# A change to a kernel

A Trainium2 kernel in raw Bass. Each change is traced through the code before it is run; then its result is given, and at the end why.

## The inputs

From the reference program:

~~~python
D_MODEL = 1024
BATCH = 1
SEQ = 256
DEPTH = 1
HG_HEADS = 4
HG_KDIM = 128
HG_VDIM = 128
HG_KWIDTH = HG_HEADS * HG_KDIM
HG_WIDTH = HG_HEADS * HG_VDIM
DA_HEADS = 4
DA_HEAD_DIM = 64
DA_WIDTH = DA_HEADS * 2 * DA_HEAD_DIM
MIX_WIDTH = HG_WIDTH + DA_WIDTH
IN_SIZES = (HG_KWIDTH, HG_KWIDTH, HG_WIDTH, HG_WIDTH, DA_WIDTH, DA_WIDTH, DA_WIDTH)
IN_WIDTH = sum(IN_SIZES)
D_FF = -(-8 * D_MODEL // (3 * 256)) * 256
CHUNK = 64
Q_BLOCK = 128
EPS = 1e-6
N_MOD = 6
GLA_HEADS = 4
GLA_DK = 128
GLA_DV = 256
GLA_QK = GLA_HEADS * GLA_DK
GLA_V = GLA_HEADS * GLA_DV
GLA_GATE_RANK = 16
GLA_GATE_TEMP = 16.0
RET_HEADS = 4
RET_DK = 256
RET_DV = 512
RET_QK = RET_HEADS * RET_DK
RET_V = RET_HEADS * RET_DV
ROPE_BASE = 10000.0
IN_SPLITS = (GLA_QK, GLA_QK, GLA_V, GLA_V, GLA_GATE_RANK, RET_QK, RET_QK, RET_V, RET_V, D_MODEL, D_MODEL)
D_IN = sum(IN_SPLITS)
N_GROUPS = 4
EXPERTS_PER_GROUP = 8
N_EXPERTS = N_GROUPS * EXPERTS_PER_GROUP
TOP_K_IN_GROUP = 2
EXPERT_HIDDEN = 512
def setup_inputs(seed=0):
    out = dict(first_inputs(seed))
    for name, value in second_inputs(seed + 1).items():
        if name != "x":
            out[name + "_2"] = value
    return out
def setup_inputs(seed=0):
    import zlib
    import numpy as np
    out = dict(_drawn_inputs(seed))
    spreads = {}
    factors = {'hgrn_gnorm_w': 3.169,
     'diff_lambda_k1': 5.668,
     'diff_lambda_q2': 5.68,
     'diff_subln_w': 7.13,
     'norm2_w': 5.772,
     'gla_norm_w_2': 11.398,
     'ret_norm_w_2': 11.847,
     'router_group_b_2': 9.086,
     'norm_ffn_w_2': 3.438,
     'router_expert_b_2': 8.0}
    for name, (base, spread) in spreads.items():
        noise = np.random.default_rng([zlib.crc32(name.encode()), seed]).standard_normal(out[name].shape)
        drawn = base * np.exp(spread * noise) if base else spread * noise
        out[name] = __import__('jax').numpy.asarray(drawn.astype(out[name].dtype))
    for name, factor in factors.items():
        out[name] = (out[name] * factor).astype(out[name].dtype)
    return out
~~~

## The kernel

This version passes the check below. Parts that the changes do not touch are left out, as marked.

~~~python
import numpy as np
from contextlib import ExitStack
import concourse.bass as bass
from concourse import mybir
from concourse.alu_op_type import AluOpType as ALU
F32 = mybir.dt.float32
F32R = mybir.dt.float32r
I32 = mybir.dt.int32
U32 = mybir.dt.uint32
ACT = mybir.ActivationFunctionType
AXX = mybir.AxisListType.X
P = 128
T = 256
TT = T // P
D = 1024
KC = D // P
EPS = 1e-6
HEADS = 4
# ... lines 19 to 28 left out
SLOT = KC * 256
ARENA = 23824
# ... lines 31 to 38 left out
    def wait_ge(self, sem, value):
        if value > self.met.get(sem.num, 0):
            self.eng.wait_ge(sem, value)
            self.met[sem.num] = value
# ... lines 43 to 45 left out
        self.parts, self.part, self.xo, self.step, self.evac = parts, part, xo, step, evac
# ... lines 47 to 49 left out
        rows = SLOT // cols * P
# ... lines 51 to 53 left out
        self.banks, self.freed = [], []
# ... lines 55 to 73 left out
def build(nc, a, out):
    ctx = ExitStack()
    with ctx:
        def sem(name):
            return ctx.enter_context(nc.semaphore(name))
        def sb(name, shape, dt=F32, ctx=ctx):
            return ctx.enter_context(nc.sbuf_tensor(name, shape, dt))
# ... lines 81 to 97 left out
        ident = sb("ident", [P, P])
        ones = sb("ones", [P, P])
# ... lines 100 to 102 left out
        scl = sb("scl", [P, 16])
        lamrow = sb("lamrow", [1, 4, 64])
        lams = sb("lams", [1, 8])
        chainm = sb("chainm", [P, HEADS * T])
        maskf = sb("masks", [P, (len(LEVELS) - 1) * P])
# ... lines 108 to 114 stand in the diff
        r1 = sb("r1", [P, T])
        epsc = sb("epsc", [P, 1])
        eps2 = sb("eps2", [P, 1])
# ... lines 118 to 121 left out
        bank = [ctx.enter_context(nc.psum_tensor(f"bank{i}", [P, 512], F32)) for i in range(8)]
# ... lines 123 to 125 left out
        scratch = Region(ARENA - 1024 - KC * T).take([P, KC, T])
# ... lines 127 to 133 left out
        aq, ak = (b1.take([P, HEADS, T]) for _ in range(2))
        av = b1.take([P, TT, 512])
        mixT = b1.take([P, KC, T])
        distc = b1.take([P, 384])
        class Gated:
            def __init__(self, sems, base, where, q, k, v, b, dv, escale, oT):
                self.q, self.k, self.v, self.b, self.dv, self.escale, self.oT = q, k, v, b, dv, escale, oT
                self.NV = dv // P
                self.lev = [[where.take([P, HEADS, T]) for _ in range(3)] for _ in range(2)]
# ... lines 143 to 151 stand in the diff
            def subs_done(self, li):
                return 2 * min(li, 7) + (5 if li == 8 else 0)
            def scores_done(self, li):
                return 2 * (li + 1) if li < 8 else 17
# ... lines 156 to 167 stand in the diff
        dW = [hst.take([P, 384]) for _ in range(2)]
        dWT = [hst.take([P, 384]) for _ in range(2)]
# ... lines 170 to 177 left out
        oG = outer.take([P, 8, T])
        b3 = Region(outer.at)
        gq, gk, gb = (b3.take([P, HEADS, T]) for _ in range(3))
# ... lines 181 to 184 left out
        GL = Gated(gated_sems, gated_base[1], Region(b3.at), gq, gk, gv, gb, 256, 1.0 / 16.0, oG)
# ... lines 186 to 211 left out
        ss = b5.take([P, 8])
# ... lines 213 to 239 left out
        def col(name, k=0):
            r = ROWS[name] + k
            return pcol[:, r:r + 1]
# ... lines 243 to 248 stand in the diff
        mix8 = pcol[:, ROWS["mixn"]:ROWS["mixn"] + 8]
# ... lines 250 to 252 left out
        G = [Gemm("hf", win(1), 0), Gemm("hq", win(0), 0), Gemm("aq", win(4), 0), Gemm("ak", win(5), 0),
# ... lines 254 to 276 left out
        by = {g.name: g for g in G}
        class Signals:
            pass
        S = Signals()
        S.res = sem("residual")
# ... lines 282 to 332 left out
        S.w_hi, S.w_lo, S.mm = sem("weights_hi"), sem("weights_lo"), sem("unit_multiplied")
        S.x_hi, S.x_lo = sem("x_hi"), sem("x_lo")
        S.d_ident, S.d_x, S.d_rows, S.d_lam = sem("d_ident"), sem("d_x"), sem("d_rows"), sem("d_lam")
        S.d_masks, S.d_gup, S.d_rotary, S.d_late = sem("d_masks"), sem("d_gup"), sem("d_rotary"), sem("d_late")
        LATE = 11 * 16
# ... lines 338 to 355 stand in the diff
        S.rot_v, S.rot_a, S.rot_o = (sem("rotary_" + n) for n in ("dve", "act", "pool"))
        class Lane:
            def __init__(self, sems, base):
# ... lines 359 to 361 left out
            def at(self, s, n):
                return s, self.base[s.num] + n
        R = [Lane(gated_sems, gated_base[2]), Lane(diff_sems, diff_base)]
        S.g_done = sem("gate_done")
        S.merged, S.xt2, S.xt2c = sem("merged"), sem("h_turned"), sem("h_tokens")
        S.ssq = sem("token_squares")
        S.rn_v, S.rn_a, S.rn, S.uT, S.uTa, S.uTv, S.lg, S.rw, S.rt, S.rp, S.posc, S.ex_a, S.ex_b = (
            sem("route_" + n) for n in ("norm_dve", "norm_act", "rows", "x_turned", "x_features_act",
                                        "x_features_dve", "logits", "weights", "dve", "places", "place_copy", "exp_group", "exp_second"))
        S.m_slots, S.m_ch, S.m_xa, S.m_xv, S.m_gu, S.m_h1, S.m_h2, S.m_wt, S.m_wc, S.m_cb, S.m_ht, S.m_hc, S.m_dn, S.m_yv, S.m_ya = (
            sem("moe_" + n) for n in ("slots", "chosen", "x_act", "x_dve", "gate_up", "gate", "hidden", "weights_turned",
                                      "weights_copy", "combined", "hidden_turned", "hidden_copy", "down", "y_dve", "y_act"))
        S.ov_v, S.ov_p = sem("over_dve"), sem("over_pe")
        S.acc = sem("moe_added")
        S.t_sq, S.t_sum, S.t_rms, S.t_rstd, S.t_out = (sem("last_norm_" + n) for n in ("squares", "sums", "rms", "rstd", "out"))
        stored = sem("stored")
        def tensor(e):
            w = Waits(e)
            free = {}
            def clear(b):
                if b in free:
                    w.wait_ge(*free[b])
            def spin(b, n):
# ... lines 385 to 399 stand in the diff
                w.wait_ge(S.cT, 1)
                for r in range(2):
                    w.wait_ge(*landed(f"ada{n}", r))
# ... lines 403 to 406 left out
            def ada_turn(n):
# ... lines 408 to 415 left out
            def ada(step, ns):
                for n in ns:
                    step(n)
                    yield
# ... lines 420 to 452 left out
            def gated(L, ready, values_ready):
                yield
                n = 0
                for li, m in enumerate(LEVELS):
# ... lines 457 to 460 left out
                    else:
                        w.wait_ge(*L.at(L.kmul, li))
                        w.wait_ge(*L.at(L.qmul, li))
                        _, Q, K = L.lev[li % 2]
# ... lines 465 to 478 left out
                for i, (h, c0) in enumerate((h, c0) for h in range(HEADS) for c0 in range(0, L.NV, 2)):
                    b = 4 + i % 2
                    clear(b)
                    for c in range(pairs):
                        vs = slice(h * L.dv + (c0 + c) * P, h * L.dv + (c0 + c + 1) * P)
                        e.matmul(bank[b][:, c * T:(c + 1) * T], L.v[:, 0, vs], L.A0[:, h, :], start=True, stop=False,
                                 skip_group_check=True)
                        ins = e.matmul(bank[b][:, c * T + P:(c + 1) * T], L.v[:, 1, vs], L.A1[:, h, :], start=False,
                                       stop=True, skip_group_check=True)
# ... lines 488 to 505 stand in the diff
                        w.wait_ge(S.da_c, h + 1)
                        w.wait_ge(*by["av"].freed[1])
                        WT = dWT[h % 2]
                        e.matmul(bank[7][:, 0:T], av[:, 0, h * P:(h + 1) * P], WT[:, 0:T], start=True, stop=False,
                                 skip_group_check=True)
# ... lines 511 to 524 stand in the diff
                        w.wait_ge(*by["ak"].freed[1])
                        for m in range(2):
                            clear(6 + m)
                            for j, (a0, a1) in enumerate(SPAN):
                                ins = e.matmul(bank[6 + m][:, a0:a1], aq[64 * m:64 * m + 64, h, j * P:(j + 1) * P],
# ... lines 530 to 540 stand in the diff
                    for i, x in enumerate((scratch, sq2)):
# ... lines 542 to 552 stand in the diff
                for i, h in enumerate(range(lane, HEADS, 2)):
                    clear(b0)
# ... lines 555 to 615 left out
            for k in range(KC):
# ... lines 617 to 621 left out
                free[b] = (S.hT_v if k % 2 else S.hT_a, k // 2 + 1)
# ... lines 623 to 629 stand in the diff
                    clear(5)
                    w.wait_ge(S.lam_v, 4)
                    e.matmul(bank[5][:, 0:1], ones[0:1, :], lams[0:1, 5:6], start=True, stop=True).then_inc(S.lam_p, 1)
# ... lines 633 to 636 left out
            run(gemm("hq"))
# ... lines 638 to 654 stand in the diff
            w.wait_ge(S.d_gup, 16)
            for hh in range(2):
                clear(6 + hh)
                for c in range(2):
                    h = 2 * hh + c
                    e.matmul(bank[6 + hh][:, c * T:(c + 1) * T], gup[:, h * P:(h + 1) * P], gd, start=True,
# ... lines 661 to 667 stand in the diff
                run(gemm(n))
            w.wait_ge(S.fin, KC)
# ... lines 670 to 768 left out
        def scalar(e):
# ... lines 770 to 779 left out
            def gemm(name, evac=None, before=None):
                g = by[name]
                split_to(g.unit0 + 2)
                for u in range(g.nu):
                    U = g.unit0 + u
                    split_to(U + 3 if u == g.nu - 1 else min(U + 3, g.unit0 + g.nu))
                    if u == g.nu // 2 - 1:
                        yield
                if before is not None:
                    before()
                if evac is not None:
                    evac(g)
                yield
# ... lines 793 to 818 left out
            def split_x(idx, k, src, after, shift=None):
                w.wait_ge(*after)
                if x_last(idx):
                    w.wait_ge(S.mm, x_last(idx))
                if shift is None:
                    e.activation(XH[:, k, :], src, ACT.Copy).then_inc(S.x_hi, 1)
                else:
                    e.activation(XH[:, k, :], src, ACT.Identity, bias=shift).then_inc(S.x_hi, 1)
            def squares(i, k, after):
                w.wait_ge(*after)
                e.activation(scratch[:, k, :], hT[:, k, :], ACT.Square).then_inc(S.sq, 1)
            def norm_rms(i, after):
                w.wait_ge(S.consts, 2)
                e.activation(small[:, 40:41], epsc[:, 0:1], ACT.Sqrt).then_inc(S.sqrt_table, 1)
# ... lines 833 to 840 stand in the diff
            def ada_row(n):
                w.wait_ge(S.ada_p, 2 * n + 1)
                e.activation(mrow[n % 2], bank[6 + n % 2][:, :], ACT.Copy).then_inc(S.ada_a, 1)
            def ada(ns):
                for n in ns:
                    ada_row(n)
                    yield
            def gated(L):
# ... lines 849 to 860 left out
                for i in range(HEADS):
                    w.wait_ge(*L.at(L.av, i + 1))
                    e.activation(L.oT[:, i * L.NV:i * L.NV + n, :],
                                 bank[4 + i % 2][:, 0:n * T].rearrange("p (c t) -> p c t", c=n),
                                 ACT.Copy).then_inc(L.out, 1)
                yield
# ... lines 867 to 890 stand in the diff
                        for m in range(2):
                            for j, (a0, a1) in enumerate(SPAN):
                                c = 2 * m + j
# ... lines 894 to 902 stand in the diff
                for h in range(HEADS):
                    split_x(8 + h, h, mixT[:, h, :], (S.hg_g, h + 1))
# ... lines 905 to 923 left out
            def rotate():
                for i, x in enumerate((sinT, cosT)):
                    yield
                    w.wait_ge(S.rot_v, 2 + 8 * (i + 1))
                    e.activation(x, x, ACT.Sin).then_inc(S.rot_a, 1)
                    yield
            def retention(lane):
                r = R[lane]
                b0, b1_ = 4 + 2 * lane, 5 + 2 * lane
                for i, h in enumerate(range(lane, HEADS, 2)):
                    yield
                    for n, b in enumerate((b1_, b0)):
                        w.wait_ge(*r.at(r.av, 2 * i + n + 1))
                        e.activation(oR[:, 4 * h + 2 * n:4 * h + 2 * n + 2, :],
                                     bank[b][:, :].rearrange("p (c t) -> p c t", c=2), ACT.Copy).then_inc(r.out, 1)
                    yield
                    w.wait_ge(*r.at(r.s1, i + 1))
                    w.wait_ge(S.rot_v, 28)
                    if i:
                        w.wait_ge(*r.at(r.done, 4 * i))
                        w.wait_ge(*r.at(r.s2, i))
                    e.activation(mean[lane], bank[b1_][:, 0:T], ACT.Copy, scale=1.0 / 512).then_inc(r.mean, 1)
                    w.wait_ge(*r.at(r.dev, i + 1))
                    e.activation(rot[lane], oR[:, 4 * h:4 * h + 4, :], ACT.Square).then_inc(r.sq, 1)
                    yield
                    w.wait_ge(*r.at(r.s2, i + 1))
# ... lines 950 to 959 stand in the diff
            def evac_res(c):
                def evac(g):
                    for j, b in enumerate(g.banks):
                        w.wait_ge(*g.freed[j])
# ... lines 964 to 1001 left out
            weave([gemm("aq", to_features(aq, scale=0.125)), gemm("ak", to_features(ak)), gemm("av", to_tokens(av)),
                   gemm("hv", to_tokens(hv)), gemm("hg", to_features(hg, func=ACT.Silu, after=[(S.hb, 1)])),
# ... lines 1004 to 1010 stand in the diff
# ... lines 1011 to 1015 left out
            for part, (k0, kn) in enumerate([(0, 8), (8, 8), (16, 6)]):
# ... lines 1017 to 1019 left out
# ... lines 1020 to 1031 stand in the diff
            run(gemm("gd", evac_gd))
            run(gemm("gq", to_features(gq, scale=float(P) ** -0.5)))
            for h in range(HEADS):
# ... lines 1035 to 1037 left out
                e.activation(z[:, h, :], bank[6 + h // 2][:, h % 2 * T:(h % 2 + 1) * T], ACT.Identity,
                             bias=col("gkb", h)).then_inc(S.z, 1)
            weave([gemm("gk", to_features(gk)), gemm("gv0", to_tokens(gv, 0)), gemm("gv1", to_tokens(gv, 512))]
                  + [gemm(f"rq{c}", to_features(rq, 4 * c)) for c in range(2)]
                  + [gemm(f"rk{c}", to_features(rk, 4 * c, scale=1.0 / 16.0)) for c in range(2)],
                  (-1, log_decay()), (2, gated(GL)))
# ... lines 1044 to 1050 stand in the diff
            oR_done = lambda k: (S.g_done, 4 + k // 2 + 1)
# ... lines 1052 to 1125 left out
        def vector(e):
# ... lines 1127 to 1135 left out
            def gemm(name, evac=None, before=None):
                g = by[name]
                split_to(g.unit0 + 2)
                for u in range(g.nu):
                    U = g.unit0 + u
                    split_to(U + 3 if u == g.nu - 1 else min(U + 3, g.unit0 + g.nu))
                    if u == g.nu // 2 - 1:
                        yield
                if before is not None:
                    before()
                if evac is not None:
                    evac(g)
                yield
            def split_x(idx, k, src, shift=None):
                w.wait_ge(S.x_hi, idx + 1)
                if shift is None:
                    e.tensor_tensor(XL[:, k, :], src, XH[:, k, :], ALU.subtract).then_inc(S.x_lo, 1)
# ... lines 1153 to 1168 stand in the diff
            def modulation(n):
# ... lines 1170 to 1172 left out
            def ada(ns):
                for n in ns:
                    modulation(n)
                    yield
            def gated(L, ready):
# ... lines 1178 to 1230 left out
                for li, m in enumerate(LEVELS):
                    masked(li)
                    if li + 2 < len(LEVELS):
                        decayed(li + 2)
# ... lines 1235 to 1248 stand in the diff
                        Sh, Wh = dS[h % 2], dW[h % 2]
# ... lines 1250 to 1270 left out
                        for j, (a0, a1) in enumerate(SPAN):
                            e.tensor_scalar(Wh[:, a0:a1], Sh[0][:, a0:a1], dst[:, h, 8 + j:9 + j], None,
                                            ALU.mult).then_inc(S.da_w, 1)
                            w.wait_ge(S.da_w, 4 * h + 2 * j + 1)
# ... lines 1275 to 1293 stand in the diff
                    split_x(8 + h, h, mixT[:, h, :])
# ... lines 1295 to 1383 left out
            def retention(lane):
                r, A = R[lane], AT[lane]
                b0 = 4 + 2 * lane
                for i, h in enumerate(range(lane, HEADS, 2)):
# ... lines 1388 to 1402 left out
                    for c in range(4):
                        e.scalar_tensor_tensor(out=oR[:, 4 * h + c, :], in0=oR[:, 4 * h + c, :],
                                               scalar=col("retn", 4 * h + c), in1=mean[lane], op0=ALU.mult,
                                               op1=ALU.mult).then_inc(r.done, 1)
# ... lines 1407 to 1414 stand in the diff
                                           op0=ALU.mult, op1=ALU.mult).then_inc(S.fin, 1)
                    if k % 2:
                        yield
            def gate_times(dst_, base, q0, after):
                def evac(g):
                    for s in after:
                        w.wait_ge(*s)
                    for i in range(2):
                        q = q0 + i
                        o = dst_[:, base + 2 * i:base + 2 * i + 2, :]
                        w.wait_ge(*g.freed[i])
                        e.tensor_tensor(o, o, gtmp[q % 2].rearrange("p (c t) -> p c t", c=2),
                                        ALU.mult).then_inc(S.g_done, 1)
                return evac
# ... lines 1429 to 1496 left out
            e.tensor_tensor(mx, l0, l1, ALU.max).then_inc(S.lb_v, 1)
# ... lines 1498 to 1504 stand in the diff
                e.tensor_tensor(scratch[:, ks, :], hT[:, ks, :], rstd[:, :].unsqueeze(1).broadcast_to([P, 4, T]),
# ... lines 1506 to 1553 left out
            e.scalar_tensor_tensor(out=scl[:, 8:16], in0=modc[:, 32:40], scalar=1.0,
                                   in1=pcol[:, ROWS["norm2"]:ROWS["norm2"] + 8], op0=ALU.add,
                                   op1=ALU.mult).then_inc(S.scl, 1)
# ... lines 1557 to 1563 stand in the diff
                    yield from gemm(f"fg{i}")
# ... lines 1565 to 1568 left out
            for part, (k0, kn) in enumerate([(0, 8), (8, 8), (16, 6)]):
                if part:
                    split_hid(k0, kn)
                for c in range(2):
                    run(gemm(f"dn{part}_{c}", residual(40, 4 * c) if part == 2 else None,
# ... lines 1574 to 1599 stand in the diff
                run(gemm(f"mb{c}"))
# ... lines 1601 to 1785 left out
        def gpsimd(e):
            w = Waits(e)
            def gated(L, after):
# ... lines 1789 to 1795 left out
                def keys(li):
                    m = LEVELS[li]
                    E, _, K = L.lev[li % 2]
# ... lines 1799 to 1812 left out
            def rotate():
                for _ in range(4):
                    yield
                sb_ = sinT.unsqueeze(1).broadcast_to([P, HEADS, T])
                w.wait_ge(S.rot_a, 2)
                w.wait_ge(*by["rk1"].freed[1])
                for i, x in enumerate((rq, rk)):
                    if i:
                        w.wait_ge(S.rot_v, 18 + 5)
                    e.tensor_tensor(rot[1], x[:, 1::2, :], sb_, ALU.mult).then_inc(S.rot_o, 1)
                    yield
                    yield
# ... lines 1825 to 1831 left out
            run(gated(HG, []))
# ... lines 1833 to 1839 stand in the diff
            run(rotate())
# ... lines 1841 to 1950 left out
        loop = [nc.alloc_semaphore(f"loop{i}") for i in range(6)]
        first = loop[0].num
# ... lines 1953 to 2028 left out
        scale = 2.0 ** (bits - 3)
# ... lines 2030 to 2048 left out
        r1 = t - s
# ... lines 2050 to 2068 left out
~~~

## The check

Each version is built for the chip and then run in the instruction-level simulator with its race detector on. The run must end, and the outputs must be finite and agree with the reference within bounds. A version can fail by a data race, a semaphore race, a deadlock, NaN or inf, wrong values, a read of memory that it has not written, or a refusal by the build. The simulator fills memory that was never written with NaN and refuses most reads of bytes that still belong to an earlier tile. The race detector takes semaphore waits and drains, with what follows from them, as order. Queue order serves between TensorE's matmuls and transposes, except in the row-tile case below; on another engine it does not order a compute instruction's write after an earlier compute instruction's read, whatever the distance. It also counts as data races, when nothing orders them, two engines on one PSUM bank and 32-partition quadrant, reads included; two matmuls from different row tiles of one tiling mode into one bank and quadrant; and two Pool instructions in which different Q7 cores both read or both write the same 16 partitions, the cores being counted from each operand's start partition. A wait on an engine's compute instruction covers its earlier compute instructions. Most reads of SBUF or PSUM bytes last written under another tensor's name are refused, padding included.

## Change 1, to the kernel above

~~~diff
--- before.py
+++ after.py
@@ -108,7 +108,7 @@
         masks = maskf[:, :].bitcast(U32).rearrange("p (l t) -> p l t", l=len(LEVELS) - 1)
         wmix = sb("wmix", [P, 2, KC])
         flag = sb("flag", [P, 1], I32)
-        small = sb("small", [P, 64])
+        small = sb("small", [P, 96])
         c32 = sb("c32", [P, KC, 32])
         fold = sb("fold", [P, 1])
         rstd = sb("rstd", [P, T])
@@ -143,9 +143,8 @@
                 self.A0 = where.take([P, HEADS, T])
                 self.A1 = where.take([P, HEADS, P])
                 self.bl = where.take([P, HEADS, 1])
-                self.rs = self.lev[1][0]
                 (self.zero, self.sub, self.exp, self.kmul, self.qmul, self.score, self.mask, self.av, self.out, self.sq,
-                 self.ss, self.rms, self.rstd) = sems
+                 self.ss, self.rms, self.rstd, self.spread) = sems
                 self.base = base
             def at(self, s, n):
                 return s, self.base[s.num] + n
@@ -156,12 +155,12 @@
             def squares(self, h):
                 return self.lev[0][h * self.NV // HEADS][:, h * self.NV % HEADS:h * self.NV % HEADS + self.NV, :]
         gated_sems = [sem("gated_" + n) for n in ("zeroed", "exponents", "decays", "keys", "queries", "scores", "masked",
-                                                  "values", "out", "squares", "sums", "rms", "rstd")]
-        gated_n = [6, 19, 8, 8, 8, 17, 17, 4, 4, 4, 4, 4, 4]
+                                                  "values", "out", "squares", "sums", "rms", "rstd", "spread")]
+        gated_n = [6, 19, 8, 8, 8, 17, 17, 4, 4, 4, 1, 1, 1, 2]
         gated_base = [{s.num: i * n for s, n in zip(gated_sems, gated_n)} for i in range(3)]
         diff_sems = [sem("da_" + n) for n in ("scores", "biased", "max", "exp", "denominators", "weights", "turned",
-                                              "turned_copy", "values", "out", "squares", "sums", "rms", "done")]
-        diff_base = dict(zip([s.num for s in diff_sems], [8, 8, 20, 16, 8, 16, 4, 4, 4, 4, 4, 4, 4, 8]))
+                                              "turned_copy", "values", "out", "squares", "sums", "rms", "done", "spread")]
+        diff_base = dict(zip([s.num for s in diff_sems], [8, 8, 20, 16, 8, 16, 4, 4, 4, 4, 4, 2, 2, 6, 2]))
         hst = Region(b1.at)
         HG = Gated(gated_sems, gated_base[0], hst, hq, hk, hv, hb, P, 1.0, mixT)
         dS = [[hst.take([P, 384]) for _ in range(2)] for _ in range(2)]
@@ -243,6 +242,7 @@
         lbc, oml = small[:, 8:12], small[:, 12:16]
         mx, e0, e1 = small[:, 16:20], small[:, 20:24], small[:, 24:28]
         neglam, subs = small[:, 28:29], small[:, 29:30]
+        norm_cols, head_cols, da_cols = small[:, 60:64], small[:, 64:72], small[:, 72:80]
         l0 = pcol[:, ROWS["lb0"]:ROWS["lb0"] + 4]
         l1 = pcol[:, ROWS["lb1"]:ROWS["lb1"] + 4]
         fin8 = pcol[:, ROWS["fin1"]:ROWS["fin1"] + 8]
@@ -338,18 +338,19 @@
         S.consts, S.rows_T, S.pcol, S.cT = sem("consts"), sem("rows_T"), sem("pcol"), sem("cT")
         S.xT, S.hT_a, S.hT_v = sem("xT"), sem("hT_by_act"), sem("hT_by_dve")
         S.ada_p, S.ada_a, S.mod, S.xn = (sem(n) for n in ("ada_pe", "ada_act", "ada_mod", "x_normed"))
-        S.sqrt_table, S.sq, S.sqw, S.ss, S.rms, S.rstd, S.nrm = (sem("norm_" + n) for n in (
-            "table", "squares", "weighed_squares", "sums", "rms", "rstd", "scaled"))
+        S.sqrt_table, S.sq, S.sqw, S.ss, S.rms, S.rstd, S.sp, S.nrm = (sem("norm_" + n) for n in (
+            "table", "squares", "weighed_squares", "sums", "rms", "rstd", "spread", "scaled"))
         S.scl, S.lb_v, S.lb_a, S.lam_v, S.lam_a, S.lam_p, S.chain = (sem(n) for n in (
             "scl", "bounds_dve", "bounds_act", "lambda_dve", "lambda_act", "lambda_pe", "chain"))
         S.gate_v, S.gate_a, S.hb = sem("forget_dve"), sem("forget_act"), sem("forget_sum")
         S.subs = sem("subln_scaled")
         (S.da_s, S.da_b, S.da_m, S.da_e, S.da_n, S.da_w, S.da_t, S.da_c, S.da_v, S.da_o, S.da_q, S.da_ss, S.da_r,
-         S.da_d) = diff_sems
+         S.da_d, S.da_sp) = diff_sems
+        DA_NORMED = [2, 3, 4, 6]
         S.hg_n, S.hg_g = sem("hg_normed"), sem("hg_gated")
         S.wm = sem("norm_weights")
         S.r1, S.rs2 = sem("first_norm_sum"), sem("second_norm_sum")
-        S.u2, S.fin_a, S.fin_v, S.fin = (sem("first_norm_" + n) for n in ("u", "rms", "rstd", "out"))
+        S.u2, S.fin_a, S.fin = (sem("first_norm_" + n) for n in ("u", "rows", "out"))
         S.zz, S.z, S.dec_a, S.dec_v, S.gb = (sem("gla_" + n) for n in (
             "gate_pe", "gate", "decay_act", "decay_dve", "decay_sum"))
         S.oGn = sem("gla_normed")
@@ -385,15 +386,37 @@
                 clear(b)
                 for _ in range(n):
                     e.matmul(bank[b][:, 0:P], ident[:, :], ident[:, :], start=True, stop=True)
-            def norm_sums(i):
+            def token_sums(o, x, first, last):
+                for j in range(TT):
+                    ins = e.matmul(o[:, j:j + 1], x[:, j * P:(j + 1) * P], ones[:, 0:1], start=first and j == 0, stop=last,
+                                   skip_group_check=True)
+                return ins
+            def spread(o, r):
+                for j in range(TT):
+                    ins = e.matmul(o[:, j * P:(j + 1) * P], r[:, j:j + 1].broadcast_to([P, P]), ident[:, :], start=True,
+                                   stop=True)
+                return ins
+            def first_sums():
                 clear(4)
                 for k in range(KC):
                     w.wait_ge(S.consts, 1)
-                    w.wait_ge(S.sq, KC * i + k + 1)
+                    w.wait_ge(S.sq, k + 1)
                     ins = e.matmul(bank[4][:, 0:T], ones[:, :], scratch[:, k, :], start=k == 0, stop=k == KC - 1,
                                    skip_group_check=True)
                 ins.then_inc(S.ss, 1)
-                free[4] = (S.rms, i + 1)
+                free[4] = (S.rms, 1)
+            def second_norm():
+                clear(4)
+                for k in range(KC):
+                    w.wait_ge(S.sq, KC + k + 1)
+                    ins = token_sums(bank[4], scratch[:, k, :], k == 0, k == KC - 1)
+                ins.then_inc(S.ss, 1)
+                free[4] = (S.rms, 2)
+                spin(7, 6)
+                clear(5)
+                w.wait_ge(S.rstd, 2)
+                spread(bank[5], norm_cols).then_inc(S.sp, 1)
+                free[5] = (S.nrm, KC)
             def ada_sum(n):
                 b = 6 + n % 2
                 clear(b)
@@ -488,18 +511,33 @@
                     ins.then_inc(L.av, 1)
                     free[b] = L.at(L.out, i + 1)
                 yield
+                clear(4)
                 for h in range(HEADS):
-                    b = 4 + h % 2
-                    clear(b)
                     w.wait_ge(*L.at(L.sq, h + 1))
                     for c in range(L.NV):
-                        ins = e.matmul(bank[b][:, 0:T], ones[:, :], L.squares(h)[:, c, :], start=c == 0,
-                                       stop=c == L.NV - 1)
-                    ins.then_inc(L.ss, 1)
-                    free[b] = L.at(L.rms, h + 1)
+                        ins = token_sums(bank[4][:, 2 * h:2 * h + 2], L.squares(h)[:, c, :], c == 0, c == L.NV - 1)
+                ins.then_inc(L.ss, 1)
+                free[4] = L.at(L.rms, 1)
+                yield
+            def gated_spread(L, read):
+                w.wait_ge(*L.at(L.rstd, 1))
+                for i in range(2):
+                    clear(5 - i)
+                    for c in range(2):
+                        ins = spread(bank[5 - i][:, c * T:(c + 1) * T], head_cols[:, 4 * i + 2 * c:4 * i + 2 * c + 2])
+                    ins.then_inc(L.spread, 1)
+                    free[5 - i] = (read, 2 * i + 2)
                 yield
             def diff():
-                for step in range(HEADS + 3):
+                for step in range(HEADS + 4):
+                    if 1 <= step <= HEADS:
+                        h = step - 1
+                        clear(6)
+                        w.wait_ge(S.da_w, 4 * (h + 1))
+                        for c in range(3):
+                            ins = e.transpose(bank[6][:, c * P:(c + 1) * P], dW[h % 2][:, c * P:(c + 1) * P], ident[:, :])
+                        ins.then_inc(S.da_t, 1)
+                        free[6] = (S.da_c, h + 1)
                     if 2 <= step < HEADS + 2:
                         h = step - 2
                         clear(7)
@@ -511,14 +549,6 @@
                         e.matmul(bank[7][:, P:T], av[:, 1, h * P:(h + 1) * P], WT[:, T:384], start=False, stop=True,
                                  skip_group_check=True).then_inc(S.da_v, 1)
                         free[7] = (S.da_o, h + 1)
-                    if 1 <= step <= HEADS:
-                        h = step - 1
-                        clear(6)
-                        w.wait_ge(S.da_w, 4 * (h + 1))
-                        for c in range(3):
-                            ins = e.transpose(bank[6][:, c * P:(c + 1) * P], dW[h % 2][:, c * P:(c + 1) * P], ident[:, :])
-                        ins.then_inc(S.da_t, 1)
-                        free[6] = (S.da_c, h + 1)
                     if step < HEADS:
                         h = step
                         w.wait_ge(*by["aq"].freed[1])
@@ -530,11 +560,27 @@
                                                ak[64 * m:64 * m + 64, h, 0:a1 - a0], start=True, stop=True)
                             ins.then_inc(S.da_s, 1)
                             free[6 + m] = (S.da_b, 2 * h + m + 1)
-                    for h in {HEADS: (0, 1), HEADS + 1: (2,), HEADS + 2: (3,)}.get(step, ()):
+                    if step == HEADS + 1:
                         clear(6)
-                        w.wait_ge(S.da_q, h + 1)
-                        e.matmul(bank[6][:, 0:T], ones[:, :], aq[:, h, :], start=True, stop=True).then_inc(S.da_ss, 1)
-                        free[6] = (S.da_r, h + 1)
+                        for h in range(3):
+                            w.wait_ge(S.da_q, h + 1)
+                            ins = token_sums(bank[6][:, 2 * h:2 * h + 2], aq[:, h, :], True, True)
+                        ins.then_inc(S.da_ss, 1)
+                        free[6] = (S.da_r, 1)
+                    if step == HEADS + 2:
+                        clear(7)
+                        w.wait_ge(S.da_q, HEADS)
+                        token_sums(bank[7][:, T:T + 2], aq[:, 3, :], True, True).then_inc(S.da_ss, 1)
+                        clear(6)
+                        w.wait_ge(S.da_d, 1)
+                        for h in range(3):
+                            ins = spread(bank[6 + h // 2][:, h % 2 * T:(h % 2 + 1) * T], da_cols[:, 2 * h:2 * h + 2])
+                        ins.then_inc(S.da_sp, 1)
+                        free[6] = (S.da_d, DA_NORMED[1])
+                    if step == HEADS + 3:
+                        w.wait_ge(S.da_d, 5)
+                        spread(bank[7][:, T:2 * T], da_cols[:, 6:8]).then_inc(S.da_sp, 1)
+                        free[7] = (S.da_d, DA_NORMED[3])
                     yield
             def third_sums(ks):
                 for k in ks:
@@ -542,11 +588,18 @@
                         if k == 0:
                             clear(4 + i)
                         w.wait_ge(S.sqw if i else S.sq, k + 1 if i else 2 * KC + k + 1)
-                        ins = e.matmul(bank[4 + i][:, 0:T], ones[:, :], x[:, k, :], start=k == 0, stop=k == KC - 1,
-                                       skip_group_check=True)
+                        ins = token_sums(bank[4 + i], x[:, k, :], k == 0, k == KC - 1)
                 if k == KC - 1:
                     ins.then_inc(S.ss, 1)
                     free[4], free[5] = (S.r1, 1), (S.rs2, 1)
+            def third_spread():
+                w.wait_ge(S.rstd, 3)
+                clear(5)
+                spread(bank[5], norm_cols[:, 0:2]).then_inc(S.sp, 1)
+                free[5] = (S.u2, KC)
+                clear(6)
+                spread(bank[6], norm_cols[:, 2:4]).then_inc(S.sp, 1)
+                free[6] = (S.fin_a, 1)
             def retention(lane):
                 r, A = R[lane], AT[lane]
                 b0, b1_ = 4 + 2 * lane, 5 + 2 * lane
@@ -623,7 +676,7 @@
             w.wait_ge(S.d_rows, 14 * 16)
             e.transpose(bank[0][:, 0:P], prow, ident[:, :]).then_inc(S.rows_T, 1)
             free[0] = (S.pcol, 1)
-            norm_sums(0)
+            first_sums()
             for n in range(4):
                 ada_sum(n)
                 if n == 1:
@@ -638,17 +691,19 @@
             weave([gemm(n) for n in ("aq", "ak", "av", "hv", "hg", "wo0")],
                   (0, ada(ada_sum, range(4, 10))),
                   (-1, gated(HG, [(S.hb, 1), by["hq"].freed[1]], by["hv"].freed[1])),
-                  (0, ada(ada_turn, range(4, 10))), (4, diff()))
+                  (0, ada(ada_turn, range(4, 10))), (4, diff()), (9, gated_spread(HG, S.hg_n)))
             run(gemm("wo1"))
-            norm_sums(1)
-            spin(5, 14)
+            second_norm()
+            spin(7, 10)
             weave([gemm(f"f{x}{i}") for i in range(6) for x in "gu"], (5, ada(ada_turn, range(10, 12))),
                   (4, ada(ada_sum, range(10, 12))))
             for part in range(3):
                 run(gemm(f"dn{part}_0"))
                 run(gemm(f"dn{part}_1", (lambda: third_sums(range(4))) if part == 2 else None))
             third_sums(range(4, KC))
-            spin(7, 16)
+            spin(7, 10)
+            third_spread()
+            spin(7, 10)
             run(gemm("gd"))
             run(gemm("gq"))
             w.wait_ge(*by["gd"].freed[0])
@@ -661,7 +716,7 @@
                              stop=True).then_inc(S.zz, 1)
                 free[6 + hh] = (S.z, 2 * hh + 2)
             weave([gemm(n) for n in ("gk", "gv0", "gv1", "rq0", "rq1", "rk0", "rk1")],
-                  (2, gated(GL, [(S.gb, 1), by["gk"].freed[1]], by["gv1"].freed[1])))
+                  (2, gated(GL, [(S.gb, 1), by["gk"].freed[1]], by["gv1"].freed[1])), (13, gated_spread(GL, S.oGn)))
             weave([gemm(n) for n in ("rv0", "rv1", "rv2", "rv3", "gg0", "gg1", "ma0", "ma1")],
                   (7, retention(0)), (8, retention(1)))
             for n in ("mb0", "mb1", "rg0", "rg1", "rg2", "rg3", "bg0", "bg1"):
@@ -833,8 +888,8 @@
                 for k in range(KC):
                     squares(i, k, after(k))
                 w.wait_ge(S.ss, i + 1)
-                e.activation(rstd[:, :], bank[4][:, 0:T], ACT.Sqrt, bias=epsc[:, 0:1],
-                             scale=1.0 / D).then_inc(S.rms, 1)
+                o, ps = (norm_cols[:, 0:2], bank[4][:, 0:TT]) if i else (rstd[:, :], bank[4][:, 0:T])
+                e.activation(o, ps, ACT.Sqrt, bias=epsc[:, 0:1], scale=1.0 / D).then_inc(S.rms, 1)
             def norm_split(i, base, shift):
                 for k in range(KC):
                     split_x(base + k, k, scratch[:, k, :], (S.nrm, KC * (i - 1) + k + 1), modc[:, shift + k:shift + k + 1])
@@ -867,24 +922,24 @@
                 for h in range(HEADS):
                     w.wait_ge(*L.at(L.out, HEADS))
                     e.activation(L.squares(h), L.oT[:, h * L.NV:(h + 1) * L.NV, :], ACT.Square).then_inc(L.sq, 1)
-                    w.wait_ge(*L.at(L.ss, h + 1))
-                    e.activation(L.rs[:, h, :], bank[4 + h % 2][:, 0:T], ACT.Sqrt, bias=epsc[:, 0:1],
-                                 scale=1.0 / L.dv).then_inc(L.rms, 1)
+                w.wait_ge(*L.at(L.ss, 1))
+                e.activation(head_cols, bank[4][:, 0:2 * HEADS], ACT.Sqrt, bias=epsc[:, 0:1],
+                             scale=1.0 / L.dv).then_inc(L.rms, 1)
                 yield
             def diff():
                 for step in range(HEADS + 3):
+                    if 1 <= step <= HEADS:
+                        h = step - 1
+                        w.wait_ge(S.da_t, h + 1)
+                        if h >= 2:
+                            w.wait_ge(S.da_v, h - 1)
+                        e.activation(dWT[h % 2], bank[6][:, 0:384], ACT.Copy).then_inc(S.da_c, 1)
                     if 2 <= step < HEADS + 2:
                         h = step - 2
                         w.wait_ge(S.da_v, h + 1)
                         e.activation(mixT[:, 4 + h, :], bank[7][:, 0:T], ACT.Copy).then_inc(S.da_o, 1)
                         w.wait_ge(S.da_o, h + 1)
                         e.activation(aq[:, h, :], mixT[:, 4 + h, :], ACT.Square).then_inc(S.da_q, 1)
-                    if 1 <= step <= HEADS:
-                        h = step - 1
-                        w.wait_ge(S.da_t, h + 1)
-                        if h >= 2:
-                            w.wait_ge(S.da_v, h - 1)
-                        e.activation(dWT[h % 2], bank[6][:, 0:384], ACT.Copy).then_inc(S.da_c, 1)
                     if step < HEADS:
                         h = step
                         w.wait_ge(S.da_m, 5 * (h + 1))
@@ -894,9 +949,13 @@
                                 x = dS[h % 2][m][:, a0:a1]
                                 e.activation(x, x, ACT.Exp, bias=dst[:, h, c:c + 1],
                                              accum_out=dst[:, h, 4 + c:5 + c]).then_inc(S.da_e, 1)
-                    for h in {HEADS: (0, 1), HEADS + 1: (2,), HEADS + 2: (3,)}.get(step, ()):
-                        w.wait_ge(S.da_ss, h + 1)
-                        e.activation(ak[:, h, :], bank[6][:, 0:T], ACT.Sqrt, bias=epsc[:, 0:1],
+                    if step == HEADS + 1:
+                        w.wait_ge(S.da_ss, 1)
+                        e.activation(da_cols[:, 0:6], bank[6][:, 0:6], ACT.Sqrt, bias=epsc[:, 0:1],
+                                     scale=1.0 / P).then_inc(S.da_r, 1)
+                    if step == HEADS + 2:
+                        w.wait_ge(S.da_ss, 2)
+                        e.activation(da_cols[:, 6:8], bank[7][:, T:T + 2], ACT.Sqrt, bias=epsc[:, 0:1],
                                      scale=1.0 / P).then_inc(S.da_r, 1)
                     yield
             def out_of_hgrn():
@@ -950,10 +1009,6 @@
                     e.activation(mean[lane], bank[b0][:, 0:T], ACT.Sqrt, bias=epsc[:, 0:1],
                                  scale=1.0 / 512).then_inc(r.rms, 1)
                     yield
-            def final_norm():
-                w.wait_ge(S.rs2, 1)
-                e.activation(r1[:, :], r1[:, :], ACT.Sqrt, bias=epsc[:, 0:1], scale=1.0 / D).then_inc(S.fin_a, 1)
-                yield
             def split_all(base, x, k0, done, ks=range(KC)):
                 for k in ks:
                     split_x(base + k, k, x[:, k0 + k, :], done(k0 + k))
@@ -1004,7 +1059,7 @@
                    out_of_hgrn()],
                   (0, ada(range(4, 10))), (-1, gated(HG)), (4, diff()))
             for k in range(4, KC):
-                split_x(8 + k, k, mixT[:, k, :], (S.da_d, 2 * (k - 3)))
+                split_x(8 + k, k, mixT[:, k, :], (S.da_d, DA_NORMED[k - 4]))
             run(gemm("wo1"))
             norm_rms(1, lambda k: (S.res, k + 1))
             norm_split(1, 16, 24)
@@ -1020,12 +1075,16 @@
                 run(gemm(f"dn{part}_1", before=third_first if part == 2 else None))
             third_squares(range(4, KC))
             w.wait_ge(S.ss, 3)
-            e.activation(r1[:, :], bank[4][:, 0:T], ACT.Copy).then_inc(S.r1, 1)
+            e.activation(norm_cols[:, 2:4], bank[4][:, 0:TT], ACT.Copy).then_inc(S.r1, 1)
             w.wait_ge(S.rs2, 1)
             w.wait_ge(S.consts, 3)
-            e.activation(rstd[:, :], rstd[:, :], ACT.Sqrt, bias=eps2[:, 0:1], scale=1.0 / D).then_inc(S.rms, 1)
+            e.activation(norm_cols[:, 0:2], norm_cols[:, 0:2], ACT.Sqrt, bias=eps2[:, 0:1], scale=1.0 / D).then_inc(S.rms, 1)
+            e.activation(norm_cols[:, 2:4], norm_cols[:, 2:4], ACT.Sqrt, bias=epsc[:, 0:1], scale=1.0 / D).then_inc(S.rms, 1)
             for k in range(KC):
                 split_x(46 + k, k, scratch[:, k, :], (S.u2, k + 1))
+                if k == 0:
+                    w.wait_ge(S.sp, 3)
+                    e.activation(r1[:, :], bank[6][:, 0:T], ACT.Copy).then_inc(S.fin_a, 1)
             def evac_gd(g):
                 w.wait_ge(S.mm, g.unit0 + g.nu)
                 e.activation(gd, bank[g.banks[0]][0:16, 0:T], ACT.Copy).then_inc(S_ev["a"], 1)
@@ -1044,7 +1103,7 @@
             weave([gemm(f"rv{c}", to_tokens(rv, c * 512)) for c in range(4)]
                   + [gemm(f"gg{c}", to_gate(2 * c)) for c in range(2)]
                   + [gemm(f"ma{c}", to_features(merged, 4 * c, func=ACT.Sigmoid)) for c in range(2)],
-                  (-1, rotate()), (7, retention(0)), (8, retention(1)), (9, final_norm()))
+                  (-1, rotate()), (7, retention(0)), (8, retention(1)))
             for c in range(2):
                 run(gemm(f"mb{c}", to_features(mgb, 4 * c, func=ACT.Sigmoid, after=[R[0].at(R[0].score, 2), R[1].at(R[1].score, 2)])))
             oG_done = lambda k: (S.g_done, k // 2 + 1)
@@ -1153,16 +1212,16 @@
                 else:
                     e.scalar_tensor_tensor(out=XL[:, k, :], in0=src, scalar=shift, in1=XH[:, k, :], op0=ALU.add,
                                            op1=ALU.subtract).then_inc(S.x_lo, 1)
-            def norm_rstd(i):
-                w.wait_ge(S.rms, i + 1)
-                e.reciprocal(rstd[:, :], rstd[:, :]).then_inc(S.rstd, 1)
+            def norm_rstd(r, rms):
+                w.wait_ge(S.rms, rms)
+                e.reciprocal(r, r).then_inc(S.rstd, 1)
             def norm_apply(i, base, weight, shift):
-                w.wait_ge(S.rstd, i + 1)
+                w.wait_ge(S.sp, i)
                 w.wait_ge(S.scl, i + 1)
                 for k in range(KC + 2):
                     if k < KC:
                         e.scalar_tensor_tensor(out=scratch[:, k, :], in0=hT[:, k, :],
-                                               scalar=scl[:, weight + k:weight + k + 1], in1=rstd[:, :],
+                                               scalar=scl[:, weight + k:weight + k + 1], in1=bank[5][:, 0:T],
                                                op0=ALU.mult, op1=ALU.mult).then_inc(S.nrm, 1)
                     if k >= 2:
                         split_x(base + k - 2, k - 2, scratch[:, k - 2, :], modc[:, shift + k - 2:shift + k - 1])
@@ -1235,14 +1294,13 @@
                     if m > 1:
                         yield
                 yield
-                for h in range(HEADS):
-                    w.wait_ge(*L.at(L.rms, h + 1))
-                    e.reciprocal(L.rs[:, h, :], L.rs[:, h, :]).then_inc(L.rstd, 1)
+                w.wait_ge(*L.at(L.rms, 1))
+                e.reciprocal(head_cols, head_cols).then_inc(L.rstd, 1)
                 yield
             def diff():
                 w.wait_ge(S.pcol, 1)
                 e.tensor_scalar(subs, col("subln"), 1.0 - LAMBDA_INIT, None, ALU.mult).then_inc(S.subs, 1)
-                for step in range(HEADS + 3):
+                for step in range(HEADS + 4):
                     if step < HEADS:
                         h = step
                         slope = 2.0 ** (-8.0 * (h + 1) / HEADS)
@@ -1275,19 +1333,24 @@
                             e.scalar_tensor_tensor(out=Wh[:, a0:a1], in0=Sh[1][:, a0:a1],
                                                    scalar=dst[:, h, 10 + j:11 + j], in1=Wh[:, a0:a1], op0=ALU.mult,
                                                    op1=ALU.add).then_inc(S.da_w, 1)
-                    for h in {HEADS: (0, 1), HEADS + 1: (2,), HEADS + 2: (3,)}.get(step, ()):
-                        w.wait_ge(S.da_r, h + 1)
-                        e.reciprocal(ak[:, h, :], ak[:, h, :]).then_inc(S.da_d, 1)
-                        w.wait_ge(S.da_d, 2 * h + 1)
+                    if step == HEADS + 1:
+                        w.wait_ge(S.da_r, 1)
+                        e.reciprocal(da_cols[:, 0:6], da_cols[:, 0:6]).then_inc(S.da_d, 1)
+                    for h in {HEADS + 2: (0, 1, 2), HEADS + 3: (3,)}.get(step, ()):
+                        w.wait_ge(S.da_sp, h // 3 + 1)
                         w.wait_ge(S.subs, 1)
                         e.scalar_tensor_tensor(out=mixT[:, 4 + h, :], in0=mixT[:, 4 + h, :], scalar=subs,
-                                               in1=ak[:, h, :], op0=ALU.mult, op1=ALU.mult).then_inc(S.da_d, 1)
+                                               in1=bank[6 + h // 2][:, h % 2 * T:(h % 2 + 1) * T], op0=ALU.mult,
+                                               op1=ALU.mult).then_inc(S.da_d, 1)
+                    if step == HEADS + 2:
+                        w.wait_ge(S.da_r, 2)
+                        e.reciprocal(da_cols[:, 6:8], da_cols[:, 6:8]).then_inc(S.da_d, 1)
                     yield
             def out_of_hgrn():
                 for h in range(HEADS):
-                    w.wait_ge(*HG.at(HG.rstd, h + 1))
+                    w.wait_ge(*HG.at(HG.spread, h // 2 + 1))
                     e.scalar_tensor_tensor(out=mixT[:, h, :], in0=mixT[:, h, :], scalar=col("gn"),
-                                           in1=HG.rs[:, h, :], op0=ALU.mult, op1=ALU.mult).then_inc(S.hg_n, 1)
+                                           in1=bank[5 - h // 2][:, h % 2 * T:(h % 2 + 1) * T], op0=ALU.mult, op1=ALU.mult).then_inc(S.hg_n, 1)
                     w.wait_ge(S.hg_n, h + 1)
                     w.wait_ge(*by["hg"].freed[1])
                     e.tensor_tensor(mixT[:, h, :], mixT[:, h, :], hg[:, h, :], ALU.mult).then_inc(S.hg_g, 1)
@@ -1407,8 +1470,6 @@
                     yield
             def final_norm():
                 w.wait_ge(S.fin_a, 1)
-                e.reciprocal(r1[:, :], r1[:, :]).then_inc(S.fin_v, 1)
-                w.wait_ge(S.fin_v, 1)
                 w.wait_ge(S.u2, KC)
                 for k in range(KC):
                     e.scalar_tensor_tensor(out=hT[:, k, :], in0=hT[:, k, :], scalar=col("fin1", k), in1=r1[:, :],
@@ -1498,7 +1559,7 @@
             w.wait_ge(S.lb_v, 1)
             e.tensor_tensor(e0, l0, mx, ALU.subtract).then_inc(S.lb_v, 1)
             e.tensor_tensor(e1, l1, mx, ALU.subtract).then_inc(S.lb_v, 1)
-            norm_rstd(0)
+            norm_rstd(rstd[:, :], 1)
             w.wait_ge(S.rstd, 1)
             for half in range(2):
                 ks = slice(4 * half, 4 * half + 4)
@@ -1557,7 +1618,7 @@
             for k in range(4, KC):
                 split_x(8 + k, k, mixT[:, k, :])
             run(gemm("wo1", residual(16, 0)))
-            norm_rstd(1)
+            norm_rstd(norm_cols[:, 0:2], 2)
             norm_apply(1, 16, 8, 24)
             def gate_up():
                 for i in range(6):
@@ -1574,26 +1635,29 @@
                              before=(lambda: weighed_squares(range(4))) if part == 2 and c else None))
             weighed_squares(range(4, KC))
             w.wait_ge(S.r1, 1)
-            e.scalar_tensor_tensor(out=rstd[:, :], in0=r1[:, :], scalar=EPS, in1=bank[5][:, 0:T], op0=ALU.mult,
-                                   op1=ALU.add).then_inc(S.rs2, 1)
-            norm_rstd(2)
-            w.wait_ge(S.rstd, 3)
+            e.scalar_tensor_tensor(out=norm_cols[:, 0:2], in0=norm_cols[:, 2:4], scalar=EPS, in1=bank[5][:, 0:TT],
+                                   op0=ALU.mult, op1=ALU.add).then_inc(S.rs2, 1)
+            norm_rstd(norm_cols, 4)
+            w.wait_ge(S.sp, 2)
             for k in range(KC + 2):
                 if k < KC:
                     e.scalar_tensor_tensor(out=scratch[:, k, :], in0=hT[:, k, :], scalar=wmix[:, 0, k:k + 1],
-                                           in1=rstd[:, :], op0=ALU.mult, op1=ALU.mult).then_inc(S.u2, 1)
+                                           in1=bank[5][:, 0:T], op0=ALU.mult, op1=ALU.mult).then_inc(S.u2, 1)
                 if k >= 2:
                     split_x(46 + k - 2, k - 2, scratch[:, k - 2, :])
             run(gemm("gd"))
             run(gemm("gq"))
             weave([gemm(n) for n in ("gk", "gv0", "gv1", "rq0", "rq1", "rk0", "rk1")],
                   (-1, log_decay()), (2, gated(GL, [(S.gb, 1), by["gk"].freed[1]])))
-            w.wait_ge(*GL.at(GL.rstd, HEADS))
-            for c in range(2):
-                e.scalar_tensor_tensor(out=oG[:, c::2, :], in0=oG[:, c::2, :], scalar=col("glan", c), in1=GL.rs,
-                                       op0=ALU.mult, op1=ALU.mult).then_inc(S.oGn, 1)
+            for i in range(2):
+                w.wait_ge(*GL.at(GL.spread, i + 1))
+                for c in range(2):
+                    o = oG[:, 4 * i + c:4 * i + 4:2, :]
+                    e.scalar_tensor_tensor(out=o, in0=o, scalar=col("glan", c),
+                                           in1=bank[5 - i][:, :].rearrange("p (h t) -> p h t", h=2), op0=ALU.mult,
+                                           op1=ALU.mult).then_inc(S.oGn, 1)
             weave([gemm(f"rv{c}") for c in range(4)]
-                  + [gemm(f"gg{c}", gate_times(oG, 4 * c, 2 * c, [(S.oGn, 2)])) for c in range(2)]
+                  + [gemm(f"gg{c}", gate_times(oG, 4 * c, 2 * c, [(S.oGn, 4)])) for c in range(2)]
                   + [gemm(f"ma{c}") for c in range(2)],
                   (-1, rotate()), (7, retention(0)), (8, retention(1)), (9, final_norm()))
             for c in range(2):
@@ -1833,7 +1897,7 @@
             w.wait_ge(S.x_lo, 54)
             e.dma_start(gup, a["gla_gk_up_2"][0]).then_inc(S.d_gup, 16)
             run(gated(GL, []))
-            w.wait_ge(S.oGn, 2)
+            w.wait_ge(S.oGn, 4)
             e.dma_start(posi, a["positions_2"].partition_broadcast(P).rearrange("p o t -> p (o t)")).then_inc(S.d_rotary, 16)
             e.dma_start(theta, a["theta"]).then_inc(S.d_rotary, 16)
             e.dma_start(dec, a["decay"]).then_inc(S.d_rotary, 16)
~~~

### Trace

1. The diff, hunk by hunk:
   - `small` grows from 64 to 96 columns.
   - `Gated` drops `rs` and gains a `spread` semaphore. `gated_n` ends 4, 1, 1, 1, 2 (squares, sums, rms, rstd, spread).
   - `diff_base` ends 2, 2, 6, 2 (sums, rms, done, spread).
   - `norm_cols` 60:64, `head_cols` 64:72 and `da_cols` 72:80 are views of `small`.
   - `S.sp`, `S.da_sp` and `DA_NORMED` are new; `S.fin_v` goes.
   - TensorE: `token_sums`, `spread`, `first_sums`, `second_norm` (banks 4, 5); `gated` sums in bank 4; `gated_spread` in banks 5, 4; `diff` gets HEADS+4 steps, its transpose moves ahead of the values, sums and spreads use banks 6 and 7; `third_sums`, `third_spread` use banks 4, 5, 6; new weave entries and spins.
   - ScalarE: Sqrt on columns; the copy in `diff` moves up; `final_norm` goes; `r1` is copied from bank 6.
   - VectorE: reciprocals on columns; multiplications read PSUM; the oG normalisation takes four instructions.
   - Pool waits `S.oGn` at 4.

2. Growth of `small` is 32 fp32 = 128 bytes per partition, so no space sum is needed. Lines that might also use columns 60:64 are left out.

3. Is the arithmetic of `token_sums` right? Stationary is a [128 features, 128 tokens] block, moving is `ones[:, 0:1]`, output [128 tokens, 1]. For k=0, j=0 `start` clears the whole bank's bits; j=1 has no start, finds clear bits and overwrites; k=1..7 add to both columns. The Trainium skill's PSUM page gives this idiom for disjoint columns. In `gated`, head h starts again in columns 2h:2h+2 and clears bits of heads already finished, whose data stays. For NV=2, c=0 starts and c=1 adds. The sums hold.

4. Is `spread` right? Stationary element [k, m] is r[k, j] for all m, moving is the identity, so output [m, n] is r[n, j], the value of token n on every partition. j=0 fills columns 0:128 and j=1 128:256; the second start clears bits only, and nothing accumulates. Values agree with the old broadcast sums.

5. Semaphore counts. `S.rms`: 1 first, 2 second, 3 and 4 in the third norm; VectorE waits 4 there, and `S.rstd` becomes 3, as `third_spread` waits. `S.sp`: 1, then 2 and 3; VectorE waits 2, ScalarE 3. `da_d`: reciprocal 1, heads 0, 1, 2 give 2, 3, 4, reciprocal 5, head 3 gives 6; `DA_NORMED` 2, 3, 4, 6 matches, and base 6 matches. `oGn`: four increments, awaited as 4. All consistent.

6. Third norm overlap: ScalarE writes `norm_cols[:, 2:4]`, VectorE reads it after `w.wait_ge(S.r1, 1)`, and ScalarE rewrites it after `S.rs2`. Bank 5 is rewritten after `free[5] = (S.rs2, 1)`. Bank 6 is released by `S.fin_a`, after the copy to `r1`. This stretch closes.

7. Does the swap inside `diff` form a cycle? At step 2 TensorE transposes head 1, needing `da_w` 8, and then multiplies head 0 after `da_c` 1. ScalarE copies head 1 and then waits `da_v` 1. At step 3 ScalarE copies head 2 after `da_v` 1, issued at step 2. The orders agree, and no cycle appears.

8. `gated_spread` at weave place 9 waits `L.rstd`, so the sums must stand earlier in TensorE's stream. The weave body and the level loop's yields are left out, so the placement cannot be counted.

9. The end of `diff`, with HEADS=4. Step 5 on TensorE: the last values go into bank 7 columns 0:256, `free[7] = (S.da_o, 4)`; then bank 6 gets the sums of heads 0..2, `da_ss` = 1, `free[6] = (S.da_r, 1)`. ScalarE's Sqrt of bank 6 gives `da_r` = 1; VectorE's reciprocal gives `da_d` = 1.

10. Step 6 on TensorE: `clear(7)` waits `da_o` 4; `token_sums(bank[7][:, T:T + 2], aq[:, 3, :], True, True).then_inc(S.da_ss, 1)` makes `da_ss` 2. ScalarE, on `w.wait_ge(S.da_ss, 2)`, reads `bank[7][:, T:T + 2]` and makes `da_r` 2. TensorE meanwhile goes on to `clear(6)` and `w.wait_ge(S.da_d, 1)`, then the loop h=0, 1, 2 into `bank[6 + h // 2]`: banks 6, 6, 7. For h=2 it writes bank 7 columns 0:256 on all four quadrants.

11. Does anything order that write after ScalarE's read of bank 7? `clear(6)` needs only `da_r` 1, set a step before; `da_d` 1 comes from the first reciprocal. No `clear(7)` stands between the sums and the spread, and `free[7]` still names `da_o` 4. No yield falls inside the step, so no woven wait can fall between. `da_r` 2 is waited on only by VectorE, for the second reciprocal.

12. Does the reverse order hold? ScalarE's wait at 2 covers the sums, which precede the spread, so the read may overlap it. Different columns do not help: the skill's PSUM page says collisions go by bank and quadrant, and that hardware does not arbitrate. The pair is unordered.

13. A second pair of the same kind: VectorE's head 2 multiplication reads `bank[7][:, 0:T]` after `da_sp` 1, which does not wait on `da_r` 2, and its wait on that comes afterwards. It too is unordered against ScalarE's read. The later spread of head 3 waits `da_d` 5, which follows `da_r` 2, so that one is safe.

14. Weighing: sums, spreads and counts are sound in value. Weave placement is a possible fault that the printed lines do not decide. The bank 7 pair is present on every schedule, since no wait joins ScalarE's Sqrt of head 3 to TensorE's spread of head 2. The forecast is a data race on PSUM bank 7 at the end of `diff`.

Verdict before the run: it fails with a data race (chance of passing: 5 in 100).

### Result

The version failed with a data race.

~~~text
PsumBankConflict: PSUM bank conflict (core 0): Activation READ(bank7) and the earlier PE WRITE(bank7) both use PSUM bank 7, partitions 0-31, and nothing orders them: the earlier instruction is PE instruction #920 and engine Activation is only synchronized with PE instructions through #914.
Prior Instruction I-4953 :  PE Matmult out=[dt.float32@bank7_set+128:[[512, 128], [1, 128]]] in=[dt.float32@ident_set:[[128, 128], [1, 128]], dt.float32@small_set+77:[[96, 128], [0, 128]]] start_tensor_calc=True stop_tensor_calc=True tile_size=(128, 128) tile_position=(0, 0)  update:S[da_spread]++1
Current Instruction I-954 : ACT Activation wait:S[da_sums]>=2 out=[dt.float32@small_set+78:[[96, 128], [1, 2]]] in=[dt.float32@bank7_set+256:[[512, 128], [1, 2]], dt.float32@epsc_set:[[1, 128], [1, 1]], 0.0078125, 0] func=ActivationFunctionType.Sqrt  update:S[da_rms]++1
~~~

## Trying a fix

Steps 10 to 12 found it. PE #920 is the second matmul of head 2's spread (`small`+77, `bank7`+128); `da_sums>=2` covers PE only through #914, the sums. TensorE needs `da_r` 2 before the spreads, which also orders step 13's VectorE read.

~~~diff
--- before.py
+++ after.py
@@ -574,4 +574,5 @@
                         clear(6)
                         w.wait_ge(S.da_d, 1)
+                        w.wait_ge(S.da_r, 2)
                         for h in range(3):
                             ins = spread(bank[6 + h // 2][:, h % 2 * T:(h % 2 + 1) * T], da_cols[:, 2 * h:2 * h + 2])
~~~

The Sqrt of head 3 must finish before TensorE writes bank 7 again, and VectorE's head 2 read follows that write through `da_sp` 1. No count or space changes. ScalarE needs only `da_ss` 2, signalled before the new wait, so this pair forms no cycle. The risk is the left-out weave: step HEADS+3 may meet a deadlock there that the race would have hidden. Chance of passing: 77 in 100.

The patched version passed the check.

The pass confirms that the added wait removes the reported race and closes no cycle in the simulator; the patched version was not run on a chip. It cures the fault. Placed before the loop, it also holds back the spreads of heads 0 and 1 into bank 6, giving up their overlap with ScalarE's last Sqrt; a wait ahead of head 2 alone would do. The forecast's doubt about the weave guessed at left-out lines.

## Why change 1 failed

The rule comes from the check and the Trainium skill's PSUM page: conflict goes by bank and 32-partition quadrant, disjoint columns included. Before the change every head's sums went to bank 6, and `free[6] = (S.da_r, h + 1)` guarded each read. That page says the hardware does not arbitrate and that colliding readers mostly get wrong data, so a chip is exposed when the accesses overlap (not run).

The trace in hindsight. The forecast was right, and steps 10 to 12 decided it.

Step 2's "so no space sum is needed" does not follow from a growth of 128 bytes alone; the patched version keeps `small` at 96 columns and builds, which settles the space. Recounted: `da_w` 8, `DA_NORMED` 2, 3, 4, 6, and `rms` up to 4 agree with the code.

Step 13's second pair, VectorE's head 2 read against ScalarE's read of bank 7, follows from the code, but the message does not name it. In the patched version it is ordered too, since `da_sp` 1 now follows `da_r` 2.

Step 8 rested on left-out lines. The patched version passes with the same printed `gated_spread` placement, which settles that doubt in the simulator.

To carry over: when two results share a PSUM bank and a 32-partition quadrant, even in different columns, check that another engine's read of the first is ordered, before or after, against each later matmul that writes that bank and quadrant; a wait on an earlier read of another bank does not cover it.
